# A change to a kernel

A Trainium2 kernel in raw Bass. Each change is traced through the code before it is run; then its result is given, and at the end why.

## The inputs

From the reference program:

~~~python
D_MODEL = 1024
BATCH = 1
SEQ = 128
DEPTH = 2
DEC_BATCH = 1
DEC_SEQ = 512
PAST_LEN = 128
GRID_W = 64
EPS = 1e-6
ROPE_THETA = 10000.0
CHUNK = 128
Q_BLOCK = 128
ATT_HEAD_DIM = 64
ATT_WIDTH = D_MODEL // 2
ATT_HEADS = ATT_WIDTH // ATT_HEAD_DIM
ATT_KV_HEADS = ATT_HEADS // 4
ATT_KV_WIDTH = ATT_KV_HEADS * ATT_HEAD_DIM
SSD_WIDTH = D_MODEL // 2
SSD_HEAD_DIM = 64
SSD_HEADS = SSD_WIDTH // SSD_HEAD_DIM
SSD_GROUPS = 2
SSD_STATE = 64
SSD_CONV = 5
SSD_XBC = SSD_WIDTH + 2 * SSD_GROUPS * SSD_STATE
L0_IN = ATT_WIDTH + 2 * ATT_KV_WIDTH + SSD_WIDTH + SSD_XBC + 2 * SSD_HEADS
RET_HEADS = 4
RET_QK_WIDTH = D_MODEL
RET_V_WIDTH = 2 * D_MODEL
RET_DK = RET_QK_WIDTH // RET_HEADS
RET_DV = RET_V_WIDTH // RET_HEADS
L1_IN = 2 * RET_QK_WIDTH + 2 * RET_V_WIDTH
D_FF = -(-8 * D_MODEL // (3 * 256)) * 256
kernel_name = "hybrid_ssd_gqa_retention_diffusion_step"
F32 = jnp.float32
~~~

The reference program's inputs, by name, type and shape:

~~~text
x_prompt: float32 [1, 128, 1024]
x_sample: float32 [1, 512, 1024]
c: float32 [1, 1024]
cache_k0: float32 [1, 128, 2, 64]
cache_v0: float32 [1, 128, 2, 64]
state_ssd0: float32 [1, 2, 8, 64, 64]
state_ret1: float32 [1, 2, 4, 256, 512]
c_ctx: float32 [1024]
l0_w_ada: float32 [1024, 6144]
l0_b_ada: float32 [6144]
l0_norm_mix: float32 [1024]
l0_norm_ffn: float32 [1024]
l0_w_in: float32 [1024, 2064]
l0_w_out: float32 [1024, 1024]
l0_q_gain: float32 [64]
l0_k_gain: float32 [64]
l0_conv_w: float32 [5, 768]
l0_conv_b: float32 [768]
l0_dt_bias: float32 [2, 8]
l0_a_log: float32 [2, 8]
l0_d_skip: float32 [8]
l0_ssd_gain: float32 [512]
l0_w_gate: float32 [1024, 2816]
l0_w_up: float32 [1024, 2816]
l0_w_down: float32 [2816, 1024]
l1_w_ada: float32 [1024, 6144]
l1_b_ada: float32 [6144]
l1_norm_mix: float32 [1024]
l1_norm_ffn: float32 [1024]
l1_w_in: float32 [1024, 6144]
l1_w_out: float32 [2048, 1024]
l1_decay: float32 [2, 4]
l1_ret_gain: float32 [2048]
l1_w_gate: float32 [1024, 2816]
l1_w_up: float32 [1024, 2816]
l1_w_down: float32 [2816, 1024]
final_norm: float32 [1024]
~~~

## The kernel

This version passes the check below. Parts that the changes do not touch are left out, as marked.

~~~python
import itertools
import concourse.bass as bass
from concourse import mybir
from contextlib import ExitStack, contextmanager
P = 128
D = 1024
KT = D // P
N_CTX = 128
N_LAT = 512
N = N_CTX + N_LAT
TT = N // P
GRID_W = 64
LT = N_LAT // P
HALF = N // 2
# ... lines 15 to 35 left out
W = 256
SLOT = KT * W
# ... lines 38 to 48 left out
class Line:
    def __init__(self, eng, own):
        self.e, self.last = eng, own
# ... lines 52 to 54 left out
    def up(self, name, k=1):
        self.last = name
        return self.told(name, k)
# ... lines 58 to 60 left out
    def ended(self):
        return self.value(self.last, self.made[self.last])
    def next(self, name, k=1):
        self.took[name] = self.took.get(name, 0) + k
        return self.value(name, self.took[name])
# ... lines 66 to 69 left out
    def now(self, name, behind=0):
        return self.value(name, self.took[name] - behind)
    def skip(self, name, k=1):
        self.took[name] = self.took.get(name, 0) + k
# ... lines 74 to 80 left out
        for now, was in ((self.made, made), (self.took, took)):
# ... lines 82 to 129 left out
    "hf_ready": "a tile of h whole; then a sum over its halves of tokens and features (GpSimd)",
# ... lines 131 to 147 left out
def trunk_kernel(nc, I, O):
# ... lines 149 to 152 left out
    with ctx:
# ... lines 154 to 156 left out
        h_hi, h_lo = sb("h_hi", [P, KT, N], f32r), sb("h_lo", [P, KT, N], f32r)
# ... lines 158 to 160 left out
        w_hi = [sb(f"w_hi{s}", [P, SLOT], f32r) for s in range(2)]
        w_lo = [sb(f"w_lo{s}", [P, SLOT], f32r) for s in range(2)]
# ... lines 163 to 289 left out
        gq = sb("gq", [P, 6, 2, N], f32r)
# ... lines 291 to 293 left out
        h_full = sb("h_full", [P, KT, N])
        sb.at = tbuf_at
        sums = sb("sums", [P, 3, 4 * P])
# ... lines 297 to 302 left out
        acc = ctx.enter_context(nc.psum_tensor("acc", [P, 4, 512], f32))
# ... lines 304 to 312 left out
        S = {name: ctx.enter_context(nc.semaphore(name)) for names in SIGNALS for name in names.split()}
# ... lines 314 to 330 left out
        ring_at = {e: k for k, e in enumerate(RING)}
# ... lines 332 to 335 left out
        pair = lambda r: acc[:, 2 * r:2 * r + 2, 0:HALF]
# ... lines 337 to 345 left out
        COPIER = ["y_by_dve" if n % 2 else "y_by_act" for n in range(2 * TT)]
        OUT_BANKS = [mix[:, n, :] for n in (1, 2, 3)] + [acc[:, n, :] for n in range(4)]
        out_bank = lambda n: OUT_BANKS[n % len(OUT_BANKS)]
# ... lines 349 to 356 stand in the diff
        N_PAIRS = FIRSTS[-1]
        PARTS_MADE = [(0, "P1")]
        for i in range(N_PAIRS):
            PARTS_MADE += [(i, "P6"), (i, "P7"), (i, "P5"), (i, "P2"), (i, "P3")]
            PARTS_MADE += [(i, "P4"), (i + 1, "P1")] if i + 1 in FIRSTS else [(i + 1, "P1"), (i, "P4")]
        part_at = {p: n + 1 for n, p in enumerate(PARTS_MADE)}
        BY_ACT = [(i, name) for i in range(N_PAIRS) for name in ("seed", "U2", "P7", "C11", "C12")]
        act_at = {p: n + 1 for n, p in enumerate(BY_ACT)}
        BY_DVE = [(i, name) for i in range(N_PAIRS) for name in ("C22", "C21")]
        dve_at = {p: n + 1 for n, p in enumerate(BY_DVE)}
        @block.sync
        def _(eng):
# ... lines 369 to 376 left out
            def slot():
                s = job[0] % 2
                job[0] += 1
                if sp.due(f"w_lo{s}", 1):
                    eng.wait_ge(S[f"w_lo{s}"], sp.now(f"w_lo{s}", 1))
# ... lines 382 to 395 left out
            def ada_panel(w, n):
                s = ada[0] % 2
                ada[0] += 1
                if sp.due("ada_used", 2):
                    eng.wait_ge(S["ada_used"], sp.now("ada_used", 2))
# ... lines 401 to 443 left out
            for n in ADA_PE:
# ... lines 445 to 447 left out
                elif k:
                    eng.wait_ge(S[f"w_lo{k - 1}"], 4)
# ... lines 450 to 484 left out
            def fast_ffn():
                gate, up, down = (I[f"l1_w_{n}"] for n in ("gate", "up", "down"))
                for f0, plain, fast in FAST_CHUNKS:
# ... lines 488 to 495 left out
                    nf = plain + fast
# ... lines 497 to 523 left out
        def _(eng):
            pe = Line(eng, "pe")
            job, tile = [0], [1]
            mm = eng.matmul
            def next_tile():
                r = tile[0] % 2
                tile[0] += 1
                if pe.due(f"acc_free{r}", 1):
                    eng.wait_ge(S[f"acc_free{r}"], pe.now(f"acc_free{r}", 1))
                return r
            def next_job():
                s = job[0] % 2
                job[0] += 1
                eng.wait_ge(S[f"w_lo{s}"], pe.next(f"w_lo{s}"))
                return s
            def tile_a(s, xh, xl, kts, col, cols=W, came=None, at=None):
                r = next_tile()
                for k in range(kts):
                    if came == "h_ready":
                        eng.wait_ge(S["h_hi"], pe.next("h_hi"))
                    for n, (w, x) in enumerate(((w_hi[s], xh), (w_lo[s], xh), (w_hi[s], xl))):
                        if came and n == (2 if came == "h_ready" else 0):
                            eng.wait_ge(S[came], pe.next(came))
                        if at and n != 1:
                            name = ("h_hi", "h_ready")[n // 2]
                            eng.wait_ge(S[name], at[name] + k + 1)
                        for b in range(2):
                            last = mm(acc[:, 2 * r + b, 0:HALF], w[:, k * cols + col:k * cols + col + P],
                                      x[:, k, b * HALF:(b + 1) * HALF],
                                      start=(k == 0 and n == 0), stop=(k == kts - 1 and n == 2))
                last.then_inc(S[f"acc_ready{r}"], pe.up(f"acc_ready{r}"))
            def first_pair(s):
                r = [next_tile() for _ in range(2)]
                for k in range(KT):
                    for name, products in (("h_hi", ((w_hi[s], h_hi), (w_lo[s], h_hi))), ("h_ready", ((w_hi[s], h_lo),))):
                        eng.wait_ge(S[name], pe.next(name))
                        for c in range(2):
# ... lines 561 to 565 left out
                            if k == KT - 1 and name == "h_ready":
                                last.then_inc(S[f"acc_ready{r[c]}"], pe.up(f"acc_ready{r[c]}"))
# ... lines 568 to 577 left out
            def tile_b(s, t):
# ... lines 579 to 583 left out
                last.then_inc(S[f"acc_ready{r}"], pe.up(f"acc_ready{r}"))
# ... lines 585 to 619 left out
            def rms_sum(warmed=0, counted=False):
                for n, part in enumerate((sq_sum, sq)):
                    if n:
                        warm(warmed)
                    eng.wait_ge(S["sq_done"], pe.now("sq_done", 1 - n) if counted else pe.next("sq_done"))
# ... lines 625 to 644 left out
            for n in range(2 * TT):
                t, half = divmod(n, 2)
                if pe.due("x_T_read", 2):
                    eng.wait_ge(S["x_T_read"], pe.now("x_T_read", 2))
# ... lines 649 to 692 left out
            eng.wait_ge(S["x_T_read"], pe.now("x_T_read"))
# ... lines 694 to 696 left out
            for j in range(8):
# ... lines 698 to 717 left out
                if j == 5:
# ... lines 719 to 725 left out
                    last.then_inc(S[f"acc_ready{r}"], pe.up(f"acc_ready{r}"))
            eng.wait_ge(S["acc_free0"], pe.now("acc_free0"))
            eng.wait_ge(S["acc_free1"], pe.now("acc_free1"))
# ... lines 729 to 920 left out
                    tile_a(s, h_hi, h_lo, ST, c * P, 2 * W, came="h_ready" if j == c == 0 else None)
# ... lines 922 to 927 left out
                    tile_a(s, h_hi[:, ST:, :], h_lo[:, ST:, :], ST, c * P, 2 * W, came="h_ready" if j == c == 0 else None)
            def ffn(l):
# ... lines 930 to 941 left out
                for m, (f0, nf) in enumerate(CHUNKS):
# ... lines 943 to 953 left out
                    for j in range(4):
                        s = next_job()
                        tile_a(s, gu_hi, gu_lo, nf, 0, came="gu_ready" if j == 0 else None)
                        tile_a(s, gu_hi, gu_lo, nf, P)
                        if l == 0 and m < 2 and j == 1:
                            ada_add(m % 2)
            def fast_ffn():
                rms(counted=True)
                s0 = job[0] % 2
                factors = {name: [t[s0 ^ a][:, k * 4 * P:(k + 1) * 4 * P] for t in (w_hi, w_lo)]
                           for a in range(2) for k, name in enumerate(FACTORS[a])}
                tokens = {"B11": (h_hi, h_lo, LOW_K, FIRST_T), "B21": (h_hi, h_lo, HIGH_K, FIRST_T), "B22": (h_hi, h_lo, HIGH_K, LAST_T)}
                tokens |= {name: (t_hi, t_lo, *T_OF[name]) for name in T_OF}
                XB, YB = ([mix[:, b + i, 0:HALF] for i in range(2)] for b in (0, 2))
                r0 = tile[0] % 2
                WB = [acc[:, 2 * (r0 ^ i), 0:HALF] for i in range(2)]
                def product(out, w, x, first):
                    (wh, wl), (xh, xl, ks, cols) = factors[w], tokens[x]
                    for k in range(4):
                        for n, (a, b) in enumerate(((wh, xh), (wl, xh), (wh, xl))):
                            last = mm(out, a[:, k * P:(k + 1) * P], b[:, ks.start + k, cols], start=first and k == n == 0,
                                      stop=k == 3 and n == 2, skip_group_check=True)
                    last.then_inc(S["part_made"], pe.up("part_made"))
                def p1(i):
                    if i >= 2:
# ... lines 979 to 995 stand in the diff
                    eng.wait_ge(S["op_lo"], pe.next("op_lo"))
                    eng.wait_ge(S["bank_by_dve"], dve_at[i, "C22"])
                    product(Y_, "S4", "B22", False)
                    if follows:
                        p1(i + 1)
                    eng.wait_ge(S["op_lo"], pe.next("op_lo"))
                    if i == 0:
                        eng.wait_ge(S["h_ready"], pe.next("h_ready"))
                    product(W_, "A22", "T4", False)
                i = 0
                for f0, plain, fast in FAST_CHUNKS:
                    nf = plain + fast
                    for f in range(plain):
                        s = next_job()
                        if f == 0:
                            first_pair(s)
                            for b in range(2):
                                mm(YB[b], ident, squares[:, :, :].rearrange("p a b -> p (a b)")[:, 0:HALF], start=True, stop=True)
                            continue
# ... lines 1015 to 1041 stand in the diff
            for name in mixed:
                pe.skip(name, KT)
            per = {"w_lo0": 4, "w_lo1": 4, "acc_free0": 8, "acc_free1": 8, "acc_ready0": 8, "acc_ready1": 8, "v_half": 1, "v_made": TT,
# ... lines 1045 to 1047 left out
            with pe.loop(RH, per):
                for j in range(2):
                    s = next_job()
                    for c in range(2):
                        tile_a(s, h_hi, h_lo, KT, c * P, at=mixed if j == c == 0 else None)
                for j in range(2):
                    s = next_job()
                    for t in range(TT):
                        if j == 0 and t in (0, 2):
                            eng.wait_ge(S[f"acc_free{t // 2}"], pe.now(f"acc_free{t // 2}"))
                        for k in range(KT // 2):
                            x, cols = j * KT // 2 + k, slice(k * DV, (k + 1) * DV)
                            for n, (a, w) in enumerate(((h_hi, w_hi[s]), (h_hi, w_lo[s]), (h_lo, w_hi[s]))):
                                last = mm(V_BANKS[t], a[:, x, tok(t)], w[:, cols],
# ... lines 1062 to 1136 left out
            for n in range(2 * TT):
                half, t = divmod(n, TT)
                if n == 3:
                    rms_sum()
                    for r in range(2):
                        eng.wait_ge(S[f"acc_free{r}"], pe.now(f"acc_free{r}"))
# ... lines 1143 to 1151 left out
        def _(eng):
# ... lines 1153 to 1155 left out
            def split_hi():
# ... lines 1157 to 1159 left out
                act(w_hi[s][:, :], raw[s][:, :], ACT.Copy).then_inc(S[f"w_hi{s}"], ac.up(f"w_hi{s}"))
# ... lines 1161 to 1163 left out
            def tile_of():
                r = tile[0] % 2
                tile[0] += 1
                eng.wait_ge(S[f"acc_ready{r}"], ac.next(f"acc_ready{r}"))
                return r
            def pass_tiles(n):
                for _ in range(n - 1):
                    ac.skip(f"acc_ready{tile[0] % 2}")
                    tile[0] += 1
                tile_of()
# ... lines 1174 to 1176 left out
            def modulate(l, m):
                for k in range(KT):
                    eng.wait_ge(S["normed"], ac.next("normed"))
# ... lines 1180 to 1208 left out
            for j in range(8):
# ... lines 1210 to 1212 left out
                if j < 3:
                    for t in range(TT):
# ... lines 1215 to 1223 left out
                        if j:
                            eng.wait_ge(S[ac.last], ac.ended())
                            eng.sem_inc(S[f"acc_free{r}"], ac.told(f"acc_free{r}"))
# ... lines 1227 to 1229 left out
                else:
                    for c in range(2):
# ... lines 1232 to 1235 left out
                        if j < 6:
# ... lines 1237 to 1241 left out
                            eng.sem_inc(S[f"acc_free{r}"], ac.told(f"acc_free{r}"))
                            eng.wait_ge(S[ac.last], ac.ended())
                            eng.sem_inc(S["xb_in"], ac.told("xb_in"))
                        else:
                            act(halves(zT[:, i - 6, :]), pair(r), ACT.Silu).then_inc(S["act"], ac.up("act"))
                            eng.wait_ge(S[ac.last], ac.ended())
                            eng.sem_inc(S[f"acc_free{r}"], ac.told(f"acc_free{r}"))
# ... lines 1249 to 1260 left out
                if j == 5:
                    r = tile_of()
                    act(halves(dtT), acc[0:DTS, 2 * r:2 * r + 2, 0:HALF], ACT.Copy).then_inc(S["act"], ac.up("act"))
                    eng.wait_ge(S[ac.last], ac.ended())
                    eng.sem_inc(S[f"acc_free{r}"], ac.told(f"acc_free{r}"))
# ... lines 1266 to 1405 left out
            def ffn(l):
# ... lines 1407 to 1410 left out
                for f0, nf in CHUNKS:
                    per = {"acc_ready0": 2, "acc_ready1": 2, "acc_free0": 2, "silu_ready": 2, "gu32_ready": 2, "gu_hi": 2,
                           "gu_ready": 2, "raw_in0": 32, "raw_in1": 32, "w_hi0": 1, "w_hi1": 1, "act": 2}
                    with ac.loop(nf // 2, per) as i:
                        for s in range(2):
# ... lines 1416 to 1418 left out
                            eng.sem_inc(S[f"acc_free{r}"], ac.told(f"acc_free{r}"))
# ... lines 1420 to 1437 left out
            def fast_ffn():
# ... lines 1439 to 1443 left out
                slot_of = lambda i: s0 ^ (i % 2)
                XB, YB = ([mix[:, b + i, 0:HALF] for i in range(2)] for b in (0, 2))
                r0 = tile[0] % 2
# ... lines 1447 to 1452 left out
                def a11(i):
                    s = slot_of(i)
                    eng.wait_ge(S[f"raw_in{s}"], ac.next(f"raw_in{s}", 32))
                    high_of("A11", block(s, 2), i, "P1")
                def three_sums(i):
                    eng.wait_ge(S["sums"], 2 * i + 1)
                    if i:
                        eng.wait_ge(S["part_made"], part_at[i - 1, "P5"])
                    act(w_hi[s0][:, 0:12 * P], sums[:, :, :].rearrange("p a n -> p (a n)"), ACT.Copy).then_inc(S["op_hi"], ac.up("op_hi"))
                def a12_s4(i):
                    high_of("A12", block(slot_of(i), 3), i, "P2")
                    eng.wait_ge(S["sums"], 2 * i + 2)
                    high_of("S4", sum4[:, :], i, "P3")
                def gu_high(f):
                    eng.wait_ge(S["gu32_ready"], ac.next("gu32_ready"))
                    act(gq[:, f, 0, :], gu2[:, :], ACT.Copy).then_inc(S["gu_hi"], ac.up("gu_hi"))
                def seed(i):
                    eng.wait_ge(S["part_made"], part_at[i, "P1"])
                    act(YB[i % 2], XB[i % 2], ACT.Copy).then_inc(S["bank_by_act"], ac.up("bank_by_act"))
                def silu_half(i, n, bank):
                    eng.wait_ge(S["part_made"], part_at[i, ("P2", "P3")[n]])
# ... lines 1474 to 1480 stand in the diff
                    job[0] += 1
                    if used:
                        eng.wait_ge(S["part_made"], part_at[used])
                    eng.wait_ge(S[f"raw_in{s}"], ac.next(f"raw_in{s}", 32))
                    act(w_hi[s][:, 0:n], raw[s][:, 0:n], ACT.Copy).then_inc(S[f"w_hi{s}"], ac.up(f"w_hi{s}"))
                i = 0
                for f0, plain, fast in FAST_CHUNKS:
                    nf = plain + fast
                    for f in range(plain):
                        r = tile_of()
                        act(halves(silu2[:, :]), pair(r), ACT.Silu).then_inc(S["act"], ac.up("act"))
                        eng.wait_ge(S[ac.last], ac.ended())
                        eng.sem_inc(S[f"acc_free{r}"], ac.told(f"acc_free{r}"))
# ... lines 1494 to 1500 stand in the diff
                            a11(0)
                        gu_high(f)
# ... lines 1503 to 1512 stand in the diff
                        job[0] += 1
                        if n:
                            gu_high(plain + n - 1)
                        elif f0:
# ... lines 1517 to 1519 left out
                        if n < fast - 1:
                            a11(i + 1)
                        high_of("A22", block(slot_of(i), 1), i, "P4")
# ... lines 1523 to 1525 left out
                        if n < fast - 1:
                            three_sums(i + 1)
                        else:
                            panel_high(nf * (W if nf == 6 else 2 * W), i, "P5")
                        silu_half(i, 1, YB)
                        if n < fast - 1:
                            seed(i + 1)
                            a12_s4(i + 1)
                        i += 1
                    gu_high(nf - 1)
                    cols = W if nf == 6 else 2 * W
                    panels = D // cols
                    final = i == N_PAIRS
                    for j in range(panels):
                        if j < panels - 1:
                            if j == 0:
                                panel_high(nf * cols, i - 1, "P4")
                                pass_tiles(cols // P)
                            else:
                                panel_high(nf * cols)
                                pass_tiles(cols // P)
                        else:
# ... lines 1548 to 1554 stand in the diff
                                act(ada_row[:, 0:1], ones[:, 0:1], ACT.Sqrt)
                            for k in range(j * per, (j + 1) * per):
                                eng.wait_ge(S["x_final"], ac.next("x_final"))
# ... lines 1558 to 1567 left out
            with ac.loop(RH, per):
                for j in range(2):
                    for c in range(2):
                        r = tile_of()
# ... lines 1572 to 1574 left out
                        eng.sem_inc(S[f"acc_free{r}"], ac.told(f"acc_free{r}"))
# ... lines 1576 to 1621 left out
                for v in range(VT):
# ... lines 1623 to 1629 left out
                    eng.sem_inc(S[f"acc_free{r}"], ac.told(f"acc_free{r}"))
# ... lines 1631 to 1655 left out
        def _(eng):
# ... lines 1657 to 1659 left out
            def split_lo():
                s = job[0] % 2
                job[0] += 1
                eng.wait_ge(S[f"w_hi{s}"], v.next(f"w_hi{s}"))
                ins = tt(w_lo[s][:, :], raw[s][:, :], w_hi[s][:, :].bitcast(f32), ALU.subtract)
                ins.then_inc(S[f"w_lo{s}"], v.up(f"w_lo{s}"))
            def pass_tiles(n):
                for _ in range(n):
                    v.skip(f"acc_ready{tile[0] % 2}")
                    tile[0] += 1
            def tile_of():
                r = tile[0] % 2
                tile[0] += 1
                eng.wait_ge(S[f"acc_ready{r}"], v.next(f"acc_ready{r}"))
                return r
            def square_in(src, place, signal="sq_done"):
# ... lines 1676 to 1680 left out
                else:
                    tt(sq[:, :], src, src, ALU.mult).then_inc(S["dve"], v.up("dve"))
                    eng.wait_ge(S[v.last], v.ended())
                    tt(sq_sum[:, :], sq_sum[:, :], sq[:, :], ALU.add).then_inc(S["dve"], v.up("dve"))
# ... lines 1685 to 1689 left out
            def inverse_root(n, name="dve"):
# ... lines 1691 to 1698 left out
                ts(t, t, -0.5, 1.5, ALU.mult, ALU.add).then_inc(S["dve"], v.up("dve"))
                eng.wait_ge(S[v.last], v.ended())
                tt(out, y, t, ALU.mult).then_inc(S[name], v.up(name))
            def rms_to_inverse(width, before=None):
# ... lines 1703 to 1705 left out
                ts(stt[:, 0, 0:TT], mixf[:, 0:TT], 1.0 / width, EPS, ALU.mult, ALU.add).then_inc(S["mean"], v.up("mean"))
# ... lines 1707 to 1712 left out
            def modulate(l, m, shifts=None):
                def normed(k):
                    for cols, c in PARTS:
                        ins = st3(nbuf[k % 4][:, cols], xT[:, k, cols], gain[l][m][:, k, c:c + 1], rB[:, cols], ALU.mult, ALU.mult)
                    ins.then_inc(S["normed"], v.up("normed"))
# ... lines 1718 to 1722 left out
                for k in range(KT):
                    if ahead == 1 and k + 1 < KT:
                        if k >= 3:
                            eng.wait_ge(S["h_ready"], v.made["h_ready"] - 2)
                        if (l, m) == (1, 1) and k >= 3:
                            eng.wait_ge(S["hf_ready"], k - 2)
                        normed(k + 1)
                    if ahead == 4 and 1 <= k <= KT - 4:
                        eng.wait_ge(S["h_ready"], v.made["h_ready"])
                        normed(k + 3)
                    eng.wait_ge(S["normed"], v.made["normed"] - min(KT - 1 - k, max(ahead - 1, 1)))
# ... lines 1734 to 1737 left out
                    ins.then_inc(S["h_ready"], v.up("h_ready"))
                eng.wait_ge(S[v.last], v.ended())
            def mods(l, a, b, summed=False):
                tt(mod[l][:, a:b, :], mod[l][:, a:b, :] if summed else ADA[:, l, a:b, :],
                         b_ada[:, l, a:b].unsqueeze(2).broadcast_to([P, b - a, 2]), ALU.add).then_inc(S["mod_read"], v.up("mod_read"))
# ... lines 1743 to 1748 left out
            def into_x(l, m, d, squares=True, signal="sq_done", final=False):
# ... lines 1750 to 1756 left out
                eng.sem_inc(S[f"acc_free{r}"], v.told(f"acc_free{r}"))
# ... lines 1758 to 1780 left out
            def ada_over_partitions(l, n, b_):
                eng.wait_ge(S["ada_turned"], v.next("ada_turned"))
                out = mod[l][:, bass.ds(2 * n, 2), :].rearrange("p b c -> p (b c)")
                eng.tensor_reduce(out, mix[:, b_, :].rearrange("p (o n) -> p o n", o=4), X, ALU.add).then_inc(S["dve"], v.up("dve"))
# ... lines 1785 to 1825 left out
            tt(parts_of[2], parts_of[2], parts_of[3], ALU.add).then_inc(S["dve"], v.up("dve"))
            eng.wait_ge(S[v.last], v.ended())
            tt(sel_dg[:, :], sel_up[:, :], parts_of[2], ALU.add).then_inc(S["dve"], v.up("dve"))
# ... lines 1829 to 1852 left out
            for j in range(8):
# ... lines 1854 to 1862 left out
                if j == 2:
# ... lines 1864 to 1870 left out
                    ts(stt[:, 0, :], stt[:, 3, :], 1.0 / HD, EPS, ALU.mult, ALU.add).then_inc(S["mean"], v.up("mean"))
# ... lines 1872 to 1902 left out
                if j == 6:
# ... lines 1904 to 1914 left out
                    ts(u, e, 1.0, None, ALU.add).then_inc(S["v_step"], v.up("v_step"))
                    eng.wait_ge(S[v.last], v.ended())
                    ts(c, u, -1.0, None, ALU.add).then_inc(S["dve"], v.up("dve"))
                    eng.wait_ge(S[v.last], v.ended())
                    tt(c, e, c, ALU.subtract).then_inc(S["dve"], v.up("dve"))
# ... lines 1920 to 1926 left out
                    tt(dt_tok[:, :, :], dt_tok[:, :, :], c, ALU.add).then_inc(S["dve"], v.up("dve"))
                    eng.wait_ge(S[v.last], v.ended())
                    tt(dt_tok[:, :, :], dt_tok[:, :, :], dt_t[3][:, :, :], ALU.add).then_inc(S["dve"], v.up("dve"))
# ... lines 1930 to 2046 left out
            for u, (t, g) in enumerate(chunks):
# ... lines 2048 to 2058 left out
                if u >= 6:
                    eng.wait_ge(S["h_hi"], v.next("h_hi"))
                    ins = tt(h_lo[:, u - 6, :], attT[:, u - 6, :], h_hi[:, u - 6, :].bitcast(f32), ALU.subtract)
                    ins.then_inc(S["h_ready"], v.up("h_ready"))
# ... lines 2063 to 2084 left out
            for j in range(ST):
# ... lines 2086 to 2089 left out
                ins.then_inc(S["h_ready"], v.up("h_ready"))
# ... lines 2091 to 2098 left out
            def ffn(l):
                rms(D, split_lo)
                modulate(l, 1)
                for m, (f0, nf) in enumerate(CHUNKS):
# ... lines 2103 to 2106 left out
                    with v.loop(nf // 2, per) as i:
                        for s in range(2):
# ... lines 2109 to 2115 left out
                            eng.sem_inc(S[f"acc_free{r}"], v.told(f"acc_free{r}"))
# ... lines 2117 to 2123 left out
                            ins.then_inc(S["gu_ready"], v.up("gu_ready"))
# ... lines 2125 to 2127 left out
                    for j in range(4):
# ... lines 2129 to 2132 left out
                        if l == 0 and m < 2 and j == 1:
                            ada_over_partitions(1, f0 + nf + m, m % 2)
                        if f0 != CHUNKS[-1][0] or j < (3, 2)[l]:
                            split_lo()
            def fast_ffn():
# ... lines 2138 to 2140 left out
                parts = {name: [t[s0 ^ a][:, k * 4 * P:(k + 1) * 4 * P] for t in (w_hi, w_lo)]
                         for a in range(2) for k, name in enumerate(FACTORS[a])}
                block = lambda s, k: raw[s][:, k * 4 * P:(k + 1) * 4 * P]
                slot_of = lambda i: s0 ^ (i % 2)
                YB = [mix[:, 2 + i, 0:HALF] for i in range(2)]
                r0 = tile[0] % 2
                WB = [acc[:, 2 * (r0 ^ i), 0:HALF] for i in range(2)]
                first, second = ([t[:, b * HALF:(b + 1) * HALF] for t in (silu2, c2, gu2)] for b in range(2))
                def low_of(name, src):
                    eng.wait_ge(S["op_hi"], v.next("op_hi"))
                    hi, lo = parts[name]
                    tt(lo, src, hi.bitcast(f32), ALU.subtract).then_inc(S["op_lo"], v.up("op_lo"))
                def add_blocks(i):
                    s = slot_of(i)
                    if i == 0:
                        eng.wait_ge(S["hf_ready"], KT)
                    a21 = block(s, 0).unsqueeze(1).broadcast_to([P, 2, 4 * P])
# ... lines 2158 to 2166 stand in the diff
                    ins.then_inc(S["op_lo"], v.up("op_lo"))
                def a11(i):
                    low_of("A11", block(slot_of(i), 2))
                def a22(i):
                    s = slot_of(i)
                    low_of("A22", block(s, 1))
                    eng.wait_ge(S[v.last], v.ended())
                    eng.sem_inc(S[f"w_lo{s}"], v.told(f"w_lo{s}"))
                def c21(i, f):
                    eng.wait_ge(S["part_made"], part_at[i, "P4"])
                    silu, c, gu = first
                    tt(c, WB[i % 2], z2[:, i % 2, :], ALU.subtract).then_inc(S["bank_by_dve"], v.up("bank_by_dve"))
                    eng.wait_ge(S[v.last], v.ended())
                    tt(gu, silu, c, ALU.mult).then_inc(S["gu32_ready"], v.up("gu32_ready"))
                def c22(i):
                    eng.wait_ge(S["bank_by_act"], act_at[i, "P7"])
                    eng.wait_ge(S["part_made"], part_at[i, "P5"])
                    tt(second[1], second[1], YB[i % 2], ALU.subtract).then_inc(S["bank_by_dve"], v.up("bank_by_dve"))
# ... lines 2185 to 2188 left out
                    eng.wait_ge(S[v.last], v.ended())
                def gu_low(f):
                    eng.wait_ge(S["gu_hi"], v.next("gu_hi"))
# ... lines 2192 to 2197 stand in the diff
                    tt(t_lo[:, ks, cols], h_full[:, ks, cols], t_hi[:, ks, cols].bitcast(f32), ALU.subtract).then_inc(S["h_ready"], v.up("h_ready"))
                def panel_low(n):
                    s = job[0] % 2
                    job[0] += 1
                    eng.wait_ge(S[f"w_hi{s}"], v.next(f"w_hi{s}"))
                    ins = tt(w_lo[s][:, 0:n], raw[s][:, 0:n], w_hi[s][:, 0:n].bitcast(f32), ALU.subtract)
                    ins.then_inc(S[f"w_lo{s}"], v.up(f"w_lo{s}"))
                i = 0
                for f0, plain, fast in FAST_CHUNKS:
                    nf = plain + fast
                    cols = W if nf == 6 else 2 * W
                    for f in range(plain):
# ... lines 2210 to 2217 stand in the diff
                        eng.sem_inc(S[f"acc_free{r}"], v.told(f"acc_free{r}"))
                        eng.wait_ge(S[v.last], v.ended())
                        eng.sem_inc(S["gu32_ready"], v.told("gu32_ready"))
# ... lines 2221 to 2231 stand in the diff
                            c21(i - 1, plain + n - 1)
                        low_of("A12", block(slot_of(i), 3))
                        low_of("S4", sum4[:, :])
                        if n:
                            gu_low(plain + n - 1)
                        if n < fast - 1:
                            a11(i + 1)
# ... lines 2239 to 2245 stand in the diff
                        second_half(i)
                        i += 1
                    c21(i - 1, nf - 1)
                    gu_low(nf - 1)
                    panels = D // cols
                    final = i == N_PAIRS
                    for j in range(panels):
                        if j < panels - 1:
                            panel_low(nf * cols)
# ... lines 2255 to 2262 stand in the diff
            eng.sem_inc(S["ffn_over"], v.told("ffn_over"))
            def layer1_modulation():
                mods(1, 0, 48, True)
# ... lines 2266 to 2282 left out
            with v.loop(RH, per):
                split_lo()
                pass_tiles(2)
# ... lines 2286 to 2300 left out
                for m in range(2):
# ... lines 2302 to 2308 left out
                    tt(b, r[2], r[3], ALU.add).then_inc(S["rope_done" if m else "dve"], v.up("rope_done" if m else "dve"))
# ... lines 2310 to 2314 left out
                def low(dst, a, high, name):
                    tt(dst, a, high.bitcast(f32), ALU.subtract).then_inc(S[name], v.up(name))
# ... lines 2317 to 2415 left out
        def _(eng):
            po = Line(eng, "pool")
# ... lines 2418 to 2420 left out
            ins.then_inc(S["pads"], po.up("pads"))
            eng.wait_ge(S["conv_raw"], 3)
            eng.memset(a_rep[:, :, :, :], 0.0).then_inc(S["pads"], po.up("pads"))
            eng.wait_ge(S["a_ready"], po.next("a_ready"))
# ... lines 2425 to 2430 left out
            ins.then_inc(S["arep_ready"], po.up("arep_ready"))
# ... lines 2432 to 2439 left out
            ins.then_inc(S["c2_ready"], po.up("c2_ready"))
            eng.wait_ge(S["xw_ready"], 4)
            for t in range(TT):
                eng.wait_ge(S["xt_read"], X_ORDER.index(t) + 1)
                for d in range(2):
                    ins = eng.tensor_tensor(xd[d][:, t, :].rearrange("p (h n) -> p h n", n=HD), x_tok[:, t, :].rearrange("p (h n) -> p h n", n=HD),
                                            dt_tok[:, t, d * NH:(d + 1) * NH].unsqueeze(2).broadcast_to([P, NH, HD]), ALU.mult)
                    ins.then_inc(S["xd_ready"], po.up("xd_ready"))
            eng.wait_ge(S["ffn_over"], po.next("ffn_over"))
            for dst, src in ([(cosR[:, :], I["rope_ret"][0]), (sinR[:, :], I["rope_ret"][1]), (pcol[:, :], I["places"])]
                             + [(ramp[:, b, :], I["ramps"][b, :].partition_broadcast(P)) for b in range(2)]):
                eng.dma_start(dst, src).then_inc(S["l1_in"], po.up("l1_in", 16))
            per = {"head_used": 1, "head_in": 16 * 8, "fs_ready": 4, "fs_out0": 32, "fs_out1": 32}
            with po.loop(RH, per) as h:
                eng.wait_ge(S["head_used"], po.next("head_used"))
# ... lines 2455 to 2457 left out
                eng.dma_start(strip[:, :], I["offsets"]).then_inc(S["head_in"], po.up("head_in", 16))
                eng.dma_start(rgain[:, :], I["l1_ret_gain"][bass.ds(h * DV, DV)].rearrange("(t p) -> p t", p=P),
                                     allow_slow_non_contiguous=True).then_inc(S["head_in"], po.up("head_in", 16))
                for b in range(2):
                    ins = eng.dma_start(acol[:, b:b + 1], I["l1_decay"][b, o].partition_broadcast(P))
                    ins.then_inc(S["head_in"], po.up("head_in", 16))
                    for k in range(2):
                        ins = eng.dma_start(S0[:, b, k, :], one(I["state_ret1"][0, b, o, k * P:(k + 1) * P, :]))
                        ins.then_inc(S["head_in"], po.up("head_in", 16))
                for n in range(4):
                    b, k = divmod(n, 2)
                    eng.wait_ge(S["fs_ready"], po.next("fs_ready"))
                    eng.sem_inc(S["pool_go"], 1)
                    ins = eng.dma_start(one(O[5][0, b, o, k * P:(k + 1) * P, :]), tbuf[:, n % 2, 0:DV])
                    ins.then_inc(S[f"fs_out{n % 2}"], po.up(f"fs_out{n % 2}", 16))
            for k in range(KT):
                eng.wait_ge(S["normed"], 3 * KT + k + 1)
# ... lines 2475 to 2489 stand in the diff
        "l0_w_ada", "l0_b_ada", "l0_norm_mix", "l0_norm_ffn", "l0_w_in", "l0_w_out", "l0_q_gain", "l0_k_gain",
        "l0_conv_w", "l0_conv_b", "l0_dt_bias", "l0_a_log", "l0_d_skip", "l0_ssd_gain",
        "l0_w_gate", "l0_w_up", "l0_w_down", "l1_w_ada", "l1_b_ada", "l1_norm_mix", "l1_norm_ffn",
# ... lines 2493 to 2530 left out
~~~

## The check

Each version is built for the chip and then run in the instruction-level simulator with its race detector on. The run must end, and the outputs must be finite and agree with the reference within bounds. A version can fail by a data race, a semaphore race, a deadlock, NaN or inf, wrong values, a read of memory that it has not written, or a refusal by the build. The simulator fills memory that was never written with NaN and refuses most reads of bytes that still belong to an earlier tile. The race detector takes semaphore waits and drains, with what follows from them, as order. Queue order serves between TensorE's matmuls and transposes, except in the row-tile case below; on another engine it does not order a compute instruction's write after an earlier compute instruction's read, whatever the distance. It also counts as data races, when nothing orders them, two engines on one PSUM bank and 32-partition quadrant, reads included; two matmuls from different row tiles of one tiling mode into one bank and quadrant; and two Pool instructions in which different Q7 cores both read or both write the same 16 partitions, the cores being counted from each operand's start partition. A wait on an engine's compute instruction covers its earlier compute instructions. Most reads of SBUF or PSUM bytes last written under another tensor's name are refused, padding included.

## Change 1, to the kernel above

~~~diff
--- before.py
+++ after.py
@@ -349,8 +349,8 @@
         copied = lambda n: COPIER[:n + 1].count(COPIER[n])
         LOW_K, HIGH_K = slice(0, 4), slice(4, KT)
         FIRST_T, LAST_T = slice(0, HALF), slice(HALF, N)
-        T_PLACES = [(HIGH_K, LAST_T), (LOW_K, LAST_T), (LOW_K, FIRST_T), (HIGH_K, FIRST_T)]
-        T_OF = dict(zip(("T3", "T1", "T2", "T4"), T_PLACES))
+        T_PLACES = [(HIGH_K, LAST_T), (LOW_K, FIRST_T), (LOW_K, LAST_T), (HIGH_K, FIRST_T)]
+        T_OF = dict(zip(("T3", "T2", "T1", "T4"), T_PLACES))
         FACTORS = ("S1", "S3", "S2", "A11"), ("A12", "S4", "A22")
         FAST_CHUNKS = [(0, 2, 4)] + [(f, 0, 4) for f in range(6, FT, 4)]
         FIRSTS = list(itertools.accumulate([0] + [fast for _, _, fast in FAST_CHUNKS]))
@@ -979,17 +979,37 @@
                         eng.wait_ge(S["bank_by_act"], act_at[i - 2, "C11"])
                     eng.wait_ge(S["op_lo"], pe.next("op_lo"))
                     product(XB[i % 2], "A11", "B11", True)
-                def pair_of(i, follows):
+                def down_two(s, nf, cols, last_pair):
+                    r = [next_tile() for _ in range(2)]
+                    for ks in (range(nf - 1), range(nf - 1, nf)):
+                        for d in range(2):
+                            if d and ks[0] == 0:
+                                eng.wait_ge(S["bank_by_dve"], dve_at[last_pair, "C21"])
+                            for k in ks:
+                                if d == 0:
+                                    eng.wait_ge(S["gu_ready"], pe.next("gu_ready"))
+                                for n, (w, x) in enumerate(((w_hi[s], 0), (w_lo[s], 0), (w_hi[s], 1))):
+                                    for b in range(2):
+                                        last = mm(acc[:, 2 * r[d] + b, 0:HALF], w[:, k * cols + d * P:k * cols + (d + 1) * P],
+                                                  gq[:, k, x, b * HALF:(b + 1) * HALF],
+                                                  start=k == n == 0, stop=k == nf - 1 and n == 2)
+                            if k == nf - 1:
+                                last.then_inc(S[f"acc_ready{r[d]}"], pe.up(f"acc_ready{r[d]}"))
+                def pair_of(i, follows, n):
                     X_, Y_, W_ = XB[i % 2], YB[i % 2], WB[i % 2]
                     eng.wait_ge(S["op_lo"], pe.next("op_lo"))
                     if i == 0:
-                        eng.wait_ge(S["h_ready"], pe.next("h_ready", 3))
+                        eng.wait_ge(S["h_ready"], pe.next("h_ready", 2))
                     eng.wait_ge(S["bank_by_act"], act_at[i, "seed"])
                     product(Y_, "S2", "T2", False)
                     if i >= 2:
                         eng.wait_ge(S["bank_by_dve"], dve_at[i - 2, "C21"])
+                    if n < 2:
+                        eng.wait_ge(S[f"acc_free{r0 ^ i % 2}"], pe.now(f"acc_free{r0 ^ i % 2}"))
                     product(W_, "S3", "T3", True)
                     eng.wait_ge(S["bank_by_act"], act_at[i, "U2"])
+                    if i == 0:
+                        eng.wait_ge(S["h_ready"], pe.next("h_ready"))
                     product(Y_, "S1", "T1", False)
                     eng.wait_ge(S["op_lo"], pe.next("op_lo"))
                     product(X_, "A12", "B21", False)
@@ -1015,27 +1035,24 @@
                         tile_a(s, h_hi, h_lo, KT, 0)
                         p1(0)
                         tile_a(s, h_hi, h_lo, KT, P)
-                        for r in range(2):
-                            eng.wait_ge(S[f"acc_free{r}"], pe.now(f"acc_free{r}"))
                     for n in range(fast):
                         s = job[0] % 2
                         job[0] += 1
                         pe.skip(f"w_lo{s}")
-                        if n == 0 and f0:
-                            for r in range(2):
-                                eng.wait_ge(S[f"acc_free{r}"], pe.now(f"acc_free{r}"))
-                        pair_of(i, n < fast - 1)
+                        pair_of(i, n < fast - 1, n)
                         i += 1
                     cols = W if nf == 6 else 2 * W
                     for j in range(D // cols):
                         s = next_job()
                         for c in range(cols // P):
                             d = j * (cols // P) + c
-                            if d == 1:
-                                eng.wait_ge(S["bank_by_dve"], dve_at[i - 1, "C21"])
+                            if d == 0:
+                                down_two(s, nf, cols, i - 1)
+                            if d < 2:
+                                continue
                             if d == KT - 1 and i < N_PAIRS:
                                 p1(i)
-                            tile_a(s, gq[:, :, 0, :], gq[:, :, 1, :], nf, c * P, cols, came="gu_ready" if d == 0 else None)
+                            tile_a(s, gq[:, :, 0, :], gq[:, :, 1, :], nf, c * P, cols)
             ffn(0)
             rms()
             mixed = {name: pe.now(name) for name in ("h_hi", "h_ready")}
@@ -1474,7 +1491,7 @@
                     act(halves_of(silu2)[n], bank[i % 2], ACT.Silu).then_inc(S["bank_by_act"], ac.up("bank_by_act"))
                 def t_high(n):
                     ks, cols = T_PLACES[n]
-                    eng.wait_ge(S["hf_ready"], KT + n + 1)
+                    eng.wait_ge(S["normed"], ac.next("normed", (1, 2, 0, 1)[n]))
                     act(t_hi[:, ks, cols], h_full[:, ks, cols], ACT.Copy).then_inc(S["h_hi"], ac.up("h_hi"))
                 def panel_high(n, *used):
                     s = job[0] % 2
@@ -1494,7 +1511,9 @@
                         eng.wait_ge(S[ac.last], ac.ended())
                         eng.sem_inc(S["silu_ready"], ac.told("silu_ready"))
                         if f == 1:
+                            t_high(1)
                             t_high(2)
+                            seed(0)
                             t_high(3)
                         tile_of()
                         if f == 0:
@@ -1503,10 +1522,9 @@
                         if f == 0:
                             three_sums(0)
                             t_high(0)
-                            t_high(1)
-                            seed(0)
                     if f0:
                         seed(i)
+                        tile_of()
                     else:
                         a12_s4(0)
                     for n in range(fast):
@@ -1548,7 +1566,11 @@
                             if not final:
                                 a11(i)
                                 three_sums(i)
-                            pass_tiles(cols // P)
+                                for _ in range(cols // P - 1):
+                                    ac.skip(f"acc_ready{tile[0] % 2}")
+                                    tile[0] += 1
+                            else:
+                                pass_tiles(cols // P)
                         if final:
                             per = KT // panels
                             if j == panels - 1:
@@ -2158,9 +2180,18 @@
                     two = raw[s][:, 4 * P:12 * P].rearrange("p (a n) -> p a n", a=2)
                     tt(sums[:, 0:2, :], two, a21, ALU.add).then_inc(S["dve"], v.up("dve"))
                     eng.wait_ge(S[v.last], v.ended())
+                def add_on(i):
+                    s = slot_of(i)
+                    eng.wait_ge(S[v.last], v.ended())
                     tt(sums[:, 2, :], sums[:, 0, :], block(s, 2), ALU.add).then_inc(S["sums"], v.up("sums"))
-                    eng.wait_ge(S[v.last], v.ended())
+                def add_last(i):
+                    s = slot_of(i)
+                    eng.wait_ge(S["sums"], 2 * i + 1)
                     tt(sum4[:, :], sums[:, 2, :], block(s, 3), ALU.add).then_inc(S["sums"], v.up("sums"))
+                def add_all(i):
+                    add_blocks(i)
+                    add_on(i)
+                    add_last(i)
                 def three_low(i):
                     eng.wait_ge(S["op_hi"], v.next("op_hi"))
                     ins = tt(w_lo[s0][:, 0:12 * P], sums[:, :, :].rearrange("p a n -> p (a n)"), w_hi[s0][:, 0:12 * P].bitcast(f32), ALU.subtract)
@@ -2192,6 +2223,9 @@
                     ins = tt(gq[:, f, 1, :], gu2[:, :], gq[:, f, 0, :].bitcast(f32), ALU.subtract)
                     ins.then_inc(S["gu_ready"], v.up("gu_ready"))
                     eng.wait_ge(S[v.last], v.ended())
+                def t_sum(n, a, b, op):
+                    ks, cols = T_PLACES[n]
+                    tt(h_full[:, ks, cols], h_full[:, a[0], a[1]], h_full[:, b[0], b[1]], op).then_inc(S["normed"], v.up("normed"))
                 def t_low(n):
                     ks, cols = T_PLACES[n]
                     eng.wait_ge(S["h_hi"], v.next("h_hi"))
@@ -2210,8 +2244,11 @@
                         pass_tiles(1)
                         eng.wait_ge(S["silu_ready"], v.next("silu_ready"))
                         if f == 1:
+                            t_low(0)
+                            t_low(1)
+                            add_last(0)
+                            t_sum(3, T_PLACES[1], T_PLACES[3], ALU.add)
                             t_low(2)
-                            t_low(3)
                         r = tile_of()
                         tt(halves(gu2[:, :]), halves(silu2[:, :]), pair(r), ALU.mult).then_inc(S["dve"], v.up("dve"))
                         eng.wait_ge(S[v.last], v.ended())
@@ -2221,11 +2258,17 @@
                         if f == 0:
                             a11(0)
                             add_blocks(0)
+                            add_on(0)
                         gu_low(f)
                         if f == 0:
+                            t_sum(0, T_PLACES[2], T_PLACES[0], ALU.subtract)
+                            t_sum(2, T_PLACES[1], T_PLACES[2], ALU.subtract)
+                            eng.wait_ge(S[v.last], v.ended())
+                            t_sum(1, T_PLACES[0], T_PLACES[1], ALU.subtract)
+                            eng.wait_ge(S[v.last], v.ended())
                             three_low(0)
-                            t_low(0)
-                            t_low(1)
+                        else:
+                            t_low(3)
                     for n in range(fast):
                         job[0] += 1
                         if n:
@@ -2239,7 +2282,7 @@
                         a22(i)
                         c22(i)
                         if n < fast - 1:
-                            add_blocks(i + 1)
+                            add_all(i + 1)
                             three_low(i + 1)
                         else:
                             panel_low(nf * cols)
@@ -2255,8 +2298,13 @@
                         elif not final:
                             a11(i)
                             add_blocks(i)
-                            three_low(i)
                         for c in range(cols // P):
+                            if j == panels - 1 and not final:
+                                if c == 1:
+                                    add_on(i)
+                                    add_last(i)
+                                if c == min(2, cols // P - 1):
+                                    three_low(i)
                             into_x(1, 1, j * (cols // P) + c, squares=final, final=final)
             ffn(0)
             eng.wait_ge(S[v.last], v.ended())
@@ -2475,15 +2523,6 @@
                 for cols, c in PARTS:
                     ins = eng.tensor_scalar(h_full[:, k, cols], nbuf[k % 4][:, cols], mod[1][:, SH[1] + k, c:c + 1], None, ALU.add)
                 ins.then_inc(S["hf_ready"], po.up("hf_ready"))
-            eng.wait_ge(S["hf_ready"], KT)
-            B11, B12 = h_full[:, LOW_K, FIRST_T], h_full[:, LOW_K, LAST_T]
-            B21, B22 = h_full[:, HIGH_K, FIRST_T], h_full[:, HIGH_K, LAST_T]
-            eng.tensor_tensor(B22, B12, B22, ALU.subtract).then_inc(S["hf_ready"], po.up("hf_ready"))
-            eng.tensor_tensor(B12, B11, B12, ALU.subtract).then_inc(S["hf_ready"], po.up("hf_ready"))
-            eng.wait_ge(S["hf_ready"], KT + 2)
-            eng.tensor_tensor(B11, B22, B11, ALU.subtract).then_inc(S["hf_ready"], po.up("hf_ready"))
-            eng.wait_ge(S["hf_ready"], KT + 3)
-            eng.tensor_tensor(B21, B11, B21, ALU.add).then_inc(S["hf_ready"], po.up("hf_ready"))
             for b in range(2):
                 eng.wait_ge(S[f"fs_out{b}"], 32 * RH)
 _INS = ["x_prompt", "x_sample", "c", "cache_k0", "cache_v0", "state_ssd0", "state_ret1", "c_ctx",
~~~

### Trace

1. The hunks, in the diff's order.
- `T_PLACES`/`T_OF`: index 1 becomes (LOW_K, FIRST_T) for T2, index 2 (LOW_K, LAST_T) for T1.
- PE: adds `down_two` (acc tiles, `gu_ready`, `bank_by_dve`). `pair_of` splits the `h_ready` waits as 2+1+1 and waits on one `acc_free` for n < 2.
- PE main: drops the waits on both `acc_free`; d = 0 and 1 go to `down_two`.
- ACT: `t_high` waits on `normed`; `t_high` and `seed(0)` move; the last `tile_of` of a chunk moves behind `seed(i)`.
- DVE: `add_blocks` is split into `add_on` and `add_last`; adds `t_sum` on `h_full`; `t_low` and `three_low` move.
- Pool: loses its four sums over `h_full` and their waits.

2. Values of the sums. The removed code made B22 = B12−B22, B12 = B11−B12, B11 = B22−B11 and B21 = B11+B21. Now `t_sum(0, [2],[0])`, `t_sum(2, [1],[2])`, `t_sum(1, [0],[1])` and `t_sum(3, [1],[3], add)` make the same four. Names follow places: T3 at 0, T2 at 1, T1 at 2, T4 at 3. The values agree.

3. `normed` counts. With base 4·KT = 32, DVE makes 33 (sum 0), 34 (sum 2), 35 (sum 1), 36 (sum 3). ACT takes (1,2,0,1): `t_high(0)` waits 33, `t_high(1)` 35, `t_high(2)` 35, `t_high(3)` 36. Each covers its place. Pool's waits end at 3·KT+8 = 32 and are lower bounds. `h_hi` and `h_ready` keep order 0,1,2,3 on both engines. PE takes two (T3, T2) before S2·T2, one (T1) before S1·T1 and one (T4) before A22·T4. This closes.

4. Does DVE write `h_full` after Pool's last write? `add_blocks(0)` has `eng.wait_ge(S["hf_ready"], KT)`, ahead of every `t_sum`. Closed by that line.

5. Is each DVE access to `h_full` ordered against its neighbour? In f = 0 the queue holds:
 - `t_sum(0, T_PLACES[2], T_PLACES[0], ALU.subtract)`: reads [LOW, LAST] and [HIGH, LAST], writes [HIGH, LAST].
 - `t_sum(2, T_PLACES[1], T_PLACES[2], ALU.subtract)`: reads [LOW, FIRST] and [LOW, LAST], writes [LOW, LAST], that is `h_full[:, 0:4, 320:640]`.
 - `eng.wait_ge(S[v.last], v.ended())`, then `t_sum(1, ...)`.
 The second writes exactly the bytes the first reads as its first operand. `t_sum` holds only the `tt` and its `then_inc`, so no wait stands between. The check states that queue order off TensorE does not order a write after an earlier read. The wait that follows comes after both. `t_sum(1)` itself, which reads sum 0's output and overwrites what sum 2 read, is covered by it.

6. The removed Pool pair had the same shape with no wait and passed, so that pair needs resolving. Each Q7 core owns its 16 partitions and takes its share of instruction N+1 after its share of N (the Trainium skill, GPSIMD Engine Reference). Both operands start at partition 0, so the reader and writer of any byte are one core in sequence. The check's own Pool clause counts by cores as well. That reason is tied to Pool. On VectorE, the printed code guards this hazard: in `modulate`, `normed(k + 1)` at k >= 3 is preceded by `eng.wait_ge(S["h_ready"], v.made["h_ready"] - 2)`, a wait of DVE on its own earlier reader of `nbuf`. `gu_low` also ends in a wait before `gu2` is rewritten. The Pool precedent does not close step 5. Some doubt stays, because the check's wording makes no exception for Pool.

7. `t_sum(3)` in f = 1 writes [HIGH, FIRST] and reads sum 1's output. Sum 1 was waited for by the line before `three_low(0)`. No earlier sum reads [HIGH, FIRST]. `t_low(0)` and `t_low(1)` read other places. Closed.

8. Block sums. `add_on` writes `sums[:, 2]` after a wait on `v.last`; `add_last(0)` waits `sums` >= 1. ACT `three_sums(0)` needs 1, which `add_on(0)` gives before `gu_low(0)`. `a12_s4(0)` needs 2, given in f = 1. In later chunks `add_blocks(i)` precedes `into_x` for c = 0 and `add_on`/`add_last` come at c = 1. `three_low` comes at c = 2, or at c = 1 for two columns. `a22(i)`, which frees raw, is later. Closed.

9. Is there a cycle at the start? ACT f = 1 signals `silu_ready` before `t_high(1)`. DVE then does `t_low(0)`, `t_low(1)`, `add_last`, sum 3, `t_low(2)`. ACT's `seed(0)` needs P1, which PE issues after its first f = 1 tile and after A11's `op_lo` from f = 0. `t_high(3)` needs 36, available once `t_low(1)` has run. DVE `tile_of` needs PE's next tile, whose pair DVE freed in f = 0. No cycle.

10. `down_two`, first chunk, nf = 6, last pair 3. Tiles total an even count per chunk (4 plain, 8 down), so r[0] = r0, whose bank is WB[0]. Its last DVE reader is C21(2). `pair_of(3)` waits for C22(3), issued after C21(2), so d = 0, k = 0 may write. For d = 1, WB[1] was read by C21(3), and `dve_at[last_pair, "C21"]` is waited before its first matmul. `gu_ready` is taken for k = 0..4, then 5: six in all. Starts fall at k = n = 0, stops at k = 5; the tiles use separate banks. Closed. A middle chunk, nf = 4, takes four and also starts from an odd last pair.

11. `acc_free` in `pair_of`: n = 0 and n = 1 have opposite parities of i, so both pairs are waited for before their first W write. Closed by the `if n < 2` line.

12. ACT's chunk end: it skips cols//P − 1 tiles, then takes one `tile_of` after `seed(i)`, keeping the count. `seed(i)` overwrites YB[i%2] once P1(i) is made. PE reached that after waiting C21(i−1), hence after C22(i−2). Closed. A slot's reuse by A12 is in omitted lines; the printed `tile_of` stands before the loop over n.

13. Weighing. Counts, values, PSUM banks and progress hold. What stays open is the write of `h_full[:, LOW_K, LAST_T]` by `t_sum(2)` right behind its read by `t_sum(0)`. Both are on VectorE, with nothing ordering them on any schedule. The forecast is a data race there, tempered by the Pool pair that passed.

Verdict before the run: it fails with a data race (chance of passing: 38 in 100).

### Result

The version passed the check. It also gave the right result on a Trainium2 chip.

## Why change 1 passed

A near version failed with a data race:

~~~text
RaceCondition: Single-core race (core 0)
READ(h_full_171) without proper synchronization with prior op WRITE(h_full_171) which is DVE instruction #1671, but this READ is only synchronized with DVE instructions through #1670.
Prior Instruction I-13901 : DVE TensorTensor wait:S[normed]>=34 out=[dt.float32@h_full_171_set:[[5120, 128], [640, 4], [1, 320]]] in=[dt.float32@h_full_171_set+2880:[[5120, 128], [640, 4], [1, 320]], dt.float32@h_full_171_set:[[5120, 128], [640, 4], [1, 320]]] op=AluOpType.subtract  update:S[normed]++1
[cut]
~~~

From that version to this one:

~~~diff
--- before.py
+++ after.py
@@ -1492,5 +1492,5 @@
                 def t_high(n):
                     ks, cols = T_PLACES[n]
-                    eng.wait_ge(S["normed"], ac.next("normed"))
+                    eng.wait_ge(S["normed"], ac.next("normed", (1, 2, 0, 1)[n]))
                     act(t_hi[:, ks, cols], h_full[:, ks, cols], ACT.Copy).then_inc(S["h_hi"], ac.up("h_hi"))
                 def panel_high(n, *used):
~~~

The delicate place is ACT's high part of the `h_full` sums. DVE makes them in the order 0, 2, 1, 3, each adding one to `normed`. From base 4·KT = 32 they end at 33, 34, 35 and 36. ACT reads by place, 0, 1, 2, 3. Place 1 is the third sum made, so its reader must wait for 35.

`eng.wait_ge(S["normed"], ac.next("normed", (1, 2, 0, 1)[n]))` gives waits of 33, 35, 35 and 36. In the near version a plain `ac.next("normed")` gave 33, 34, 35 and 36. `t_high(1)` then waited only for 34.

The message's prior instruction I-13901 waits `S[normed]>=34`, reads offset 2880 (4·640 + 320, the HIGH_K, LAST_T place) and writes offset 0 (LOW_K, FIRST_T). That is `t_sum(1, T_PLACES[0], T_PLACES[1], ALU.subtract)`. The reading instruction is cut from the message. The repair raises one wait only, that of `t_high(1)` from 34 to 35, so the read is that of `t_high(1)`, synchronized only through the instruction before. The deciding rule comes from the message: a read must be synchronized with the prior write, by a wait or an explicit drain that covers it.

Sum 2's write of the bytes sum 0 reads, with no printed wait between, was not reported, and the chip's result was right. No printed line explains the detector's silence there.

The trace in hindsight. Step 13 went wrong, building on step 5. It took `t_sum(0, T_PLACES[2], T_PLACES[0], ALU.subtract)` followed by `t_sum(2, T_PLACES[1], T_PLACES[2], ALU.subtract)` as a race that nothing orders on any schedule. The overlap and the missing wait are real in the code. The check's wording predicts a report, but the run gave none, so that wording does not settle this pair.

Step 6 had the contrary evidence: the removed Pool sums put the same read and write next to each other without a wait and passed. It set this aside with an argument from Q7 cores. It also inferred from the `h_ready` wait in `modulate` that DVE needs a guard here; a wait in one place does not show that another is required. The printed code could have lowered the certainty of the forecast, but does not prove the detector's silence.

Step 3 did reach the line that matters and counted 33, 35, 35, 36 correctly.

To carry over. When sums are made in one order and read in another through a single counter, tabulate for each reader the count at which its own bytes are written. Where an unguarded write after a read on the same queue already passed in the old kernel, hold a forecast built on that shape loosely.
